# A change to a kernel

A Trainium2 kernel in Tile for eight cores. Each change is traced through the code before it is run; then its result is given, and at the end why.

## The inputs

From the reference program:

~~~python
D_MODEL = 1024
BATCH = 1
SEQ = 256
DEPTH = 2
GRID_W = 64
CTX_LEN = 256
HEAD_DIM = 64
HA = 4
DA = HEAD_DIM
HB = 8
KVB = 2
GB = HB // KVB
DH = HEAD_DIM
WINDOW = 128
BLOCK = 128
ROPE_BASE = 10000.0
N_EXPERTS = 16
N_GROUPS = 4
EXPERTS_PER_GROUP = N_EXPERTS // N_GROUPS
TOP_K = 2
D_EXPERT = 512
MOE_CHUNK = 128
EPS = 1e-6
NEG = -1e30
D_QA = HA * 2 * DA
D_VA = HA * 2 * DA
D_QB = HB * DH
D_KB = KVB * DH
D_IN = 2 * D_QA + D_VA + D_QB + 2 * D_KB
D_MIX_OUT = HA * 2 * DA + HB * DH
SPLITS = (D_QA, 2 * D_QA, 2 * D_QA + D_VA, 2 * D_QA + D_VA + D_QB, 2 * D_QA + D_VA + D_QB + D_KB)
kernel_name = "hybrid_diffattn_swa_moe_dit_block"
_drawn_inputs = setup_float32
def setup_float32(seed: int = 0) -> dict:
    key = jax.random.key(0)
    ks = jax.random.split(key, 20)
    def nrm(k, shape, s):
        return jax.random.normal(k, shape, jnp.float32) * s
    return {
        "x": nrm(ks[0], (BATCH, SEQ, D_MODEL), 1.0),
        "c": nrm(ks[1], (BATCH, D_MODEL), 1.0),
        "ctx": nrm(ks[2], (BATCH, CTX_LEN, D_MODEL), 1.0),
        "c_ctx": nrm(ks[3], (D_MODEL,), 1.0),
        "w_ada": nrm(ks[4], (DEPTH, D_MODEL, 6 * D_MODEL), 0.5 * D_MODEL ** -0.5),
        "b_ada": nrm(ks[5], (DEPTH, 6 * D_MODEL), 0.02),
        "norm_attn": 1.0 + nrm(ks[6], (DEPTH, D_MODEL), 0.05),
        "norm_ffn": 1.0 + nrm(ks[7], (DEPTH, D_MODEL), 0.05),
        "w_in": nrm(ks[8], (DEPTH, D_MODEL, D_IN), D_MODEL ** -0.5),
        "w_out": nrm(ks[9], (DEPTH, D_MIX_OUT, D_MODEL), D_MIX_OUT ** -0.5),
        "lambda_qk": nrm(ks[10], (DEPTH, 4, DA), 0.1),
        "subln": 1.0 + nrm(ks[11], (DEPTH, 2 * DA), 0.05),
        "sink": nrm(ks[12], (DEPTH, HB), 0.5),
        "w_router": nrm(ks[13], (D_MODEL, N_EXPERTS), D_MODEL ** -0.5),
        "b_router": nrm(ks[14], (N_EXPERTS,), 0.01),
        "w1": nrm(ks[15], (DEPTH, N_EXPERTS, D_MODEL, D_EXPERT), D_MODEL ** -0.5),
        "w3": nrm(ks[16], (DEPTH, N_EXPERTS, D_MODEL, D_EXPERT), D_MODEL ** -0.5),
        "w2": nrm(ks[17], (DEPTH, N_EXPERTS, D_EXPERT, D_MODEL), D_EXPERT ** -0.5),
        "norm_final": 1.0 + nrm(ks[18], (D_MODEL,), 0.05),
    }
def setup_float32(seed=0):
    import zlib
    import numpy as np
    out = dict(_drawn_inputs(seed))
    spreads = {}
    factors = {'lambda_qk': 3.661, 'sink': 24.006, 'subln': 2.9}
    for name, (base, spread) in spreads.items():
        noise = np.random.default_rng([zlib.crc32(name.encode()), seed]).standard_normal(out[name].shape)
        drawn = base * np.exp(spread * noise) if base else spread * noise
        out[name] = __import__('jax').numpy.asarray(drawn.astype(out[name].dtype))
    for name, factor in factors.items():
        out[name] = (out[name] * factor).astype(out[name].dtype)
    return out
def setup_inputs():
    return {k: jnp.asarray(v).astype(jnp.bfloat16) for k, v in setup_float32(0).items()}
~~~

## The kernel

This version passes the check below. Parts that the changes do not touch are left out, as marked.

~~~python
import math
import ml_dtypes
import numpy as np
import concourse.bass as bass
from concourse import mybir
ACT = mybir.ActivationFunctionType
ALU = mybir.AluOpType
AX = mybir.AxisListType
F32 = mybir.dt.float32
BF = mybir.dt.bfloat16
I32 = mybir.dt.int32
U32 = mybir.dt.uint32
GROUPS = [list(range(8))]
AXES = ("core_a", "core_b", "hbm")
EPS = 1e-6
NEG = -1e30
CAP = (128, 112)
MORE = 32
def input_shard_spec():
    return {
        "x": (None, AXES, None),
        "ctx": (None, AXES, None),
        "w_ada": (None, None, AXES),
        "b_ada": (None, AXES),
        "sink": (None, AXES),
        "w1": (None, AXES, None, None),
        "w3": (None, AXES, None, None),
        "w2": (None, AXES, None, None),
    }
# ... lines 30 to 32 left out
    rot = np.zeros((128, 128), np.float32)
# ... lines 34 to 49 left out
    cos, sin = np.cos(ang), np.sin(ang)
# ... lines 51 to 58 left out
def kernel(tc, ins, outs):
    nc = tc.nc
    ins = {k: v[tuple(slice(None) for _ in v.shape)] for k, v in ins.items()}
# ... lines 62 to 70 left out
    with es:
        cp = es.enter_context(tc.sbuf_pool(name="const", bufs=1))
        wp = es.enter_context(tc.sbuf_pool(name="weights", bufs=1))
        sb = es.enter_context(tc.sbuf_pool(name="work", bufs=1))
        wk = es.enter_context(tc.sbuf_pool(name="work2", bufs=2))
        ps = es.enter_context(tc.psum_pool(name="psum", bufs=1))
        def mm_ps(name):
            return ps.tile([128, 512], F32, tag="mm", bufs=5, name=name)
        def tr_ps(name):
            return ps.tile([128, 1024], BF, tag="tr", bufs=2, name=name)
        def sm_ps(name):
            return ps.tile([128, 128], F32, tag="sm", bufs=1, name=name)
        def gather(dst, dst_ap, src_ap, pattern, rearrange=False, **sizes):
            with tc.collective(replica_groups=GROUPS, shared_outs=[dst[:]], sems=1) as cc:
                (recv,) = cc.sems
                kw = dict(rearrange=pattern) if rearrange else dict(repeat=pattern)
                inc = cc.remote_dma_broadcast_einops(dst_ap, src_ap, remote_sem=recv, sizes=sizes or None, **kw)
                cc.wait_inc(recv, inc, acquire=[dst[:]])
        cTr = cp.tile([128, 2, 8], BF, name="cTr")
        sp.dma_start(out=cTr[:, 0, :], in_=ins["c"][0].rearrange("(p k) -> p k", p=128))
        sp.dma_start(out=cTr[:, 1, :], in_=ins["c_ctx"].rearrange("(p k) -> p k", p=128))
        wada = []
        wada.append(wp.tile([128, 8, 768], BF, tag="wada", bufs=1, name="wada0"))
        def order(frm, to):
            tc.add_manual_dep(
                frm.ins, to.ins.name, mybir.DependencyInfo(mybir.DependencyClass.NoSync, mybir.DependencyReason.DATA),
                reason="queue order",
            )
        table = [None]
        def actset(i, after=None):
            ld = act.add_instruction(mybir.InstLoadActFuncSet(act_func_set_id=i, name=nc.get_next_instruction_name(), engine=act.engine))
            if after is not None:
                order(ld, after)
            table[0] = ld
        def fun(*args, **kw):
            ev = act.activation(*args, **kw)
            order(ev, table[0])
            return ev
        actset(6)
        epsb = cp.tile([128, 1], F32, name="epsb")
        dve.memset(epsb[:], EPS)
        def gated(ld, after):
            if after is not None:
                tc.add_manual_dep(
                    ld.ins, after.ins.name, mybir.DependencyInfo(mybir.DependencyClass.Sync, mybir.DependencyReason.DATA),
                    reason="bulk load paced behind exchanges",
                )
        pieces = []
        def pump(n, after=None):
            for _ in range(min(n, len(pieces))):
                gated(pieces.pop(0)(), after)
        def load_ada(l):
            w = ins["w_ada"][l].rearrange("(p k) c -> p k c", k=8)
            def one(h):
                if l == 1 and h == 0:
                    wada.append(wp.tile([128, 8, 768], BF, tag="wada", bufs=1, name="wada1"))
                return sp.dma_start(out=wada[l][:, 2 * h:2 * h + 2, :], in_=w[:, 2 * h:2 * h + 2, :])
            for h in range(4):
                pieces.append(lambda h=h: one(h))
        load_ada(0)
        pump(4)
        xrow = sb.tile([64, 1024], BF, name="xrow")
        sp.dma_start(out=xrow[0:32, :], in_=ins["x"][0])
        sp.dma_start(out=xrow[32:64, :], in_=ins["ctx"][0])
        vrow = cp.tile([56, 128], BF, name="vrow")
# ... lines 136 to 141 left out
        cst = cp.tile([128, carr.shape[1]], BF, name="cst")
        act.dma_start(out=cst[:, 0:512], in_=cdram[:, 0:512])
        sp.dma_start(out=cst[:, 512:], in_=cdram[:, 512:])
        lamr = cp.tile([64, 2, 4, 64], BF, name="lamr")
# ... lines 146 to 148 left out
        snk = cp.tile([128, 2], BF, name="snk")
        pool.dma_start(out=snk[:], in_=ins["sink"].rearrange("l h -> (l h)").partition_broadcast(128))
        brt = cp.tile([64, 16], BF, name="brt")
        pool.dma_start(out=brt[:], in_=ins["b_router"].partition_broadcast(64))
        rct = cp.tile([128, 32], F32, name="rct")
        pool.dma_start(out=rct[:], in_=rdram[:, :])
        wrb = cp.tile([128, 8, 16], BF, name="wrb")
        pool.dma_start(out=wrb[:], in_=ins["w_router"].rearrange("(k p) e -> p k e", p=128))
        def cs(k):
            a, b = coff[k]
            return cst[:, a:b]
        ident, rot, utri, ones = cs("ident"), cs("rot"), cs("utri"), cs("ones")
# ... lines 161 to 163 left out
        for l in range(2):
            win.append(wp.tile([128, 8, 448], BF, name=f"win{l}"))
        def load_win(l):
            w = ins["w_in"][l].rearrange("(k p) c -> p k c", p=128)
            for dst, src, n in (
                (0, pid * 64, 64),
                (64, pid * 64 + 1536, 64),
                (128, pid * 64 + 512, 64),
                (192, (pid // 4) * 64 + 2048, 64),
                (256, (pid // 2) * 128 + 1024, 128),
                (384, (pid // 4) * 64 + 2176, 64),
            ):
                pieces.append(lambda dst=dst, src=src, n=n: sp.dma_start(out=win[l][:, :, dst:dst + n], in_=w[:, :, bass.ds(src, n)]))
        def load_wout(l):
            w = ins["w_out"][l].rearrange("(k p) c -> p k c", p=128)
            wout.append(None)
            def one(h):
                if h == 0:
                    wout[l] = wp.tile([128, 8, 1024], BF, tag="wout", bufs=1, name=f"wout{l}")
                return sp.dma_start(out=wout[l][:, 2 * h:2 * h + 2, :], in_=w[:, 2 * h:2 * h + 2, :])
            for h in range(4):
                pieces.append(lambda h=h: one(h))
        def load_exp(l):
            d = {}
            wexp.append(d)
            def one(k, e, h):
                n = 4 if k == "w2" else 8
                if h == 0:
                    d[k, e] = wp.tile([128, n, 4096 // n], BF, tag="wexp", bufs=8, name=f"{k}_{l}_{e}")
                s = slice(h * n // 2, (h + 1) * n // 2)
                return sp.dma_start(out=d[k, e][:, s, :], in_=ins[k][l, e].rearrange("(k p) f -> p k f", p=128)[:, s, :])
# ... lines 195 to 208 left out
        vT = cp.tile([128, 56], F32, name="vT")
        dve.tensor_copy(vT[:], t_[:, 0:56])
        cth = cp.tile([128, 2, 8], F32, name="cth")
# ... lines 212 to 214 left out
        cS = cp.tile([128, 8, 2], BF, name="cS")
        dve.tensor_tensor(cS[:].rearrange("p k g -> p g k"), cth[:], cTr[:], ALU.mult)
        xT = sb.tile([128, 8, 64], F32, name="xT")
# ... lines 218 to 221 left out
        wr = cp.tile([128, 8, 16], F32, name="wr")
        pool.tensor_copy(wr[:], wrb[:])
        snf = cp.tile([128, 2], F32, name="snf")
        pool.tensor_copy(snf[:], snk[:])
        brf = cp.tile([64, 16], F32, name="brf")
        dve.scalar_tensor_tensor(out=brf[:], in0=rct[0:64, 0:16], scalar=-(2.0 ** -22), in1=brt[:], op0=ALU.mult, op1=ALU.add)
        lp = cp.tile([64, 2, 2, 64], F32, name="lp")
        dve.tensor_tensor(lp[:], lamr[:, :, 0::2, :], lamr[:, :, 1::2, :], ALU.mult)
        ls = cp.tile([64, 4], F32, name="ls")
        dve.tensor_reduce(ls[:], lp[:].rearrange("p l j d -> p (l j) d"), AX.X, ALU.add)
        le = cp.tile([64, 4], F32, name="le")
        fun(le[:], ls[:], ACT.Exp)
        neglam, sublnT = [], []
        for l in range(2):
            lam_init = 0.8 - 0.6 * math.exp(-0.3 * l)
            t = cp.tile([64, 1], F32, name=f"neglam{l}")
            dve.scalar_tensor_tensor(out=t[:], in0=le[:, 2 * l + 1:2 * l + 2], scalar=-lam_init, in1=le[:, 2 * l:2 * l + 1], op0=ALU.add, op1=ALU.subtract)
            neglam.append(t)
            t = cp.tile([128, 1], F32, name=f"sublnT{l}")
# ... lines 241 to 243 left out
        def ada_mm(l):
            p_ = sm_ps(f"ada_ps{l}")
            for i in range(6):
                for k in range(8):
                    pe.matmul(p_[:, 2 * i:2 * i + 2], lhsT=wada[l][:, k, i * 128:(i + 1) * 128], rhs=cS[:, k, :], start=k == 0, stop=k == 7)
            own = sb.tile([128, 6, 2], F32, name=f"mod_own{l}")
            dve.tensor_tensor(
                own[:], p_[:, 0:12].rearrange("p (i g) -> p i g", g=2),
                vT[:, 40 + 6 * l:46 + 6 * l].unsqueeze(2).to_broadcast([128, 6, 2]), ALU.add,
            )
            return own
        def ada_gather(l, own):
            full = sb.tile([128, 96], F32, name=f"mod{l}")
            gather(full, full[:].rearrange("p (r f) -> p r f", r=8), own[:].rearrange("p i g -> p (i g)"), "R p f -> S p R f")
            v = full[:].rearrange("p (c k g) -> p c k g", c=6, k=8)
            modv.append(v)
            for lst, c6, base in ((Aa, 1, 0), (Af, 4, 16)):
                t = sb.tile([128, 8, 2], F32, name=f"A{c6}_{l}")
                g = vT[:, base + 8 * l:base + 8 * l + 8].unsqueeze(2).to_broadcast([128, 8, 2])
                dve.scalar_tensor_tensor(out=t[:], in0=v[:, c6], scalar=1.0, in1=g, op0=ALU.add, op1=ALU.mult)
                lst.append(t)
        def rsqrt(dst, src_ps, scale):
            fun(dst, src_ps, ACT.Ln, scale=scale, bias=epsb[0:src_ps.shape[0]])
            fun(dst, dst, ACT.Exp, scale=-0.5)
        def ga(ap):
            return ap.rearrange("p k (g a) -> p k g a", a=32)
        def gb(v, ks, gs):
            n, g = ks.stop - ks.start, gs.stop - gs.start
            return v[:, ks, gs].unsqueeze(3).to_broadcast([128, n, g, 32])
        def regions(nt, by_k):
            if by_k or nt == 32:
                return [(slice(4 * i, 4 * i + 4), slice(0, nt // 32)) for i in range(2)]
            return [(slice(0, 8), slice(g, g + 1)) for g in range(2)]
        def residual(parts, ys, gate, A, norm_ps, rows_ps=None):
            tmp = wk.tile([128, 8, 64], F32, tag="tmp", bufs=1, name="tmp")
            xA = wk.tile([128, 8, 64], F32, tag="xA", bufs=1, name="xA")
            sq = wk.tile([128, 8, 64], BF, tag="sq", name="sq")
# ... lines 281 to 290 left out
            if rows_ps is not None:
                n = 32 * parts[-1][1].stop
                for k in range(8):
                    pe.matmul(rows_ps[0:n], lhsT=sq[:, k, 0:n], rhs=ones[:, 0:1], start=k == 0, stop=k == 7)
            for (ks, gs) in parts:
                s = slice(32 * gs.start, 32 * gs.stop)
                dve.tensor_tensor(ga(xA[:, ks, s]), ga(xT[:, ks, s]), gb(A, ks, gs), ALU.mult)
            return xA
        def warm(lhsT, n):
            w_ps = mm_ps("warm_ps")
            for _ in range(n):
                pe.matmul(w_ps[0:lhsT.shape[-1], :], lhsT=lhsT, rhs=cs("mask"), start=True, stop=True)
        def shift_rows(l, nt):
            B = modv[l][:, 3]
            bx = wk.tile([128, 8, 64], F32, tag="xA", bufs=1, name="bx")
            pool.tensor_copy(ga(bx[:, :, 0:nt]), gb(B, slice(0, 8), slice(0, nt // 32)))
            p_ = sm_ps("bw_ps")
            for k in range(8):
                pe.matmul(p_[0:nt, 0:16], lhsT=bx[:, k, 0:nt], rhs=wr[:, k, :], start=k == 0, stop=k == 7)
            bw = sb.tile([64, 16], F32, tag="Lbw", name=f"bw{l}")
            dve.tensor_copy(bw[0:nt], p_[0:nt, 0:16])
            bb = wk.tile([128, 8, 64], BF, tag="bb", bufs=1, name="bb")
            pool.tensor_copy(bb[:, :, 0:nt], bx[:, :, 0:nt])
            r_ps = tr_ps("br_ps")
            for k in range(8):
                pe.transpose(r_ps[0:nt, 128 * k:128 * k + 128], bb[:, k, 0:nt], ident)
            brow = sb.tile([64, 1024], BF, tag="Lbrow", name=f"brow{l}")
            act.copy(brow[0:nt, :], r_ps[0:nt, :])
            return brow, bw
        def attention(l, h):
            nq = 4 if l == 0 else 2
            hT = sb.tile([128, 8, 512], BF, tag="hT", name=f"hT{l}")
            gather(hT, hT[:], h[:].rearrange("p k r -> p (k r)"), "R p f -> S p R f")
            warm(h[:, 0, :], 8)
            shifted = shift_rows(l, 16 * nq)
            hv = hT[:].rearrange("p r (k t a) -> p r k t a", k=8, t=4)
            qk = sb.tile([128, 2, 512], BF, tag="Lqk", name=f"qk{l}")
            def proj(p_, c0, n, nt):
                for k in range(8):
                    ev = pe.matmul(
                        p_[0:n, 0:128 * nt].rearrange("p (t r a) -> p t r a", t=nt, r=8), lhsT=win[l][:, k, c0:c0 + n],
                        rhs=hv[:, :, k, 0:nt, :].rearrange("p r t a -> p t r a"), start=k == 0, stop=k == 7,
                    )
                    if k == 0:
                        pump({0: 4, 128: 2, 256: 1, 384: 1}[c0], ev)
            for m in range(2):
                nt = nq if m == 0 else 4
                p_ = mm_ps(f"qk_ps{m}")
                proj(p_, 128 * m, 128, nt)
                if m == 0:
                    act.activation(qk[:, 0, 0:128 * nt], p_[:, 0:128 * nt], ACT.Copy, scale=0.125)
                else:
                    dve.tensor_copy(qk[:, 1, :], p_[:])
            v = sb.tile([128, 4, 192], BF, tag="Lv", name=f"v{l}")
            vT_ = sb.tile([128, 2, 512], BF, tag="LvT", name=f"vTt{l}")
            va_ps = mm_ps("va_ps")
            proj(va_ps, 256, 128, 4)
            rp = mm_ps("rot_ps")
            for m in range(2):
                pe.matmul(rp[:, 256 * m:256 * m + 256], lhsT=rot, rhs=qk[:, m, 0:256], start=True, stop=True)
            t1 = wk.tile([128, 2, 256], F32, tag="f1", name="rope1")
            t2 = wk.tile([128, 2, 256], F32, tag="f2", name="rope2")
            cosb = cs("cos").unsqueeze(1).to_broadcast([128, 2, 256])
            sinb = cs("sin").unsqueeze(1).to_broadcast([128, 2, 256])
            pool.tensor_tensor(t1[:], qk[:, :, 0:256], cosb, ALU.mult)
            act.copy(vT_[:, 0, :], va_ps[:])
            vb_ps = mm_ps("vb_ps")
            proj(vb_ps, 384, 64, 4)
            dve.tensor_tensor(t2[:], rp[:].rearrange("p (m c) -> p m c", m=2), sinb, ALU.mult)
            dve.tensor_tensor(qk[:, :, 0:256], t1[:], t2[:], ALU.add)
            act.copy(vT_[0:64, 1, :], vb_ps[0:64])
            snd = sb.tile([128, 4, 128], BF, tag="Lsnd", name=f"snd{l}")
            snd2 = sb.tile([128, 4, 64], BF, tag="Lsnd2", name=f"snd2{l}")
            items = [(0, t) for t in range(nq)] + [(1, t) for t in range(nq)]
            st = {}
            def scores(i):
                b, t = items[i]
                rows = slice(64 * b, 64 * b + 64)
                k0, nk = (0, 4) if t < 2 else (2, 2)
                cols = slice(128 * k0, 128 * (k0 + nk))
                s_ps = mm_ps("s_ps")
                sv = s_ps[:, 0:128 * nk]
                masked = b == 1 and t < 2
                pe.matmul(sv, lhsT=qk[rows, 0, 128 * t:128 * t + 128], rhs=qk[rows, 1, cols], start=True, stop=not masked)
                if masked:
                    pe.matmul(s_ps[:, 0:256], lhsT=ident, rhs=mask[:, t, :], start=False, stop=True)
                negm = wk.tile([128, 1], F32, tag="negm", bufs=4, name="negm")
                if b == 0:
                    dve.tensor_reduce(negm[:], sv, AX.X, ALU.max, negate=True)
                else:
                    mx = wk.tile([128, 1], F32, tag="mx", bufs=4, name="mx")
                    dve.tensor_reduce(mx[:], sv, AX.X, ALU.max)
                    dve.tensor_scalar(negm[:], mx[:], snf[:, l:l + 1], -1.0, ALU.max, ALU.mult)
                st[i] = dict(b=b, t=t, k0=k0, nk=nk, sv=sv, negm=negm)
            def expo(i):
                d = st[i]
                n = 128 * d["nk"]
                d["P"] = wk.tile([128, 512], BF, tag="P", bufs=3, name="P")
                d["sm"] = wk.tile([128, 1], F32, tag="sum", bufs=4, name="sum")
                ev = fun(d["P"][:, 0:n], d["sv"], ACT.Exp, bias=d["negm"][:], accum_out=d["sm"][:])
                if i < 4:
                    pump(1, ev)
                if d["b"] == 1:
                    d["se"] = wk.tile([128, 1], F32, tag="se", bufs=4, name="se")
                    fun(d["se"][:], snf[:, l:l + 1], ACT.Exp, bias=d["negm"][:])
            def flip(i):
                d = st[i]
                n = 128 * d["nk"]
                pt_ps = tr_ps("pt_ps")
                for k in range(d["nk"]):
                    pe.transpose(pt_ps[:, 128 * k:128 * k + 128], d["P"][:, 128 * k:128 * k + 128], ident)
                d["PT"] = wk.tile([128, 512], BF, tag="PT", bufs=3, name="PT")
                if i % 2 == 0:
                    dve.tensor_copy(d["PT"][:, 0:n], pt_ps[:, 0:n])
                else:
                    act.copy(d["PT"][:, 0:n], pt_ps[:, 0:n])
            def values(i):
                d = st[i]
                b, t = d["b"], d["t"]
                rinv = wk.tile([128, 1], F32, tag="rinv", bufs=4, name="rinv")
                if b == 1:
                    dve.tensor_tensor(d["sm"][:], d["sm"][:], d["se"][:], ALU.add)
                dve.reciprocal(rinv[:], d["sm"][:])
                o_ps = mm_ps("o_ps")
                vc = slice(0, 128) if b == 0 else slice(128, 192)
                for k in range(d["nk"]):
                    pe.matmul(o_ps[:, vc], lhsT=d["PT"][:, 128 * k:128 * k + 128], rhs=v[:, d["k0"] + k, vc], start=k == 0, stop=k == d["nk"] - 1)
                dve.tensor_scalar((snd if b == 0 else snd2)[:, t, :], o_ps[:, vc], rinv[:], None, ALU.mult)
            scores(0)
            scores(1)
            vt_ps = tr_ps("vt_ps")
            for t in range(4):
                pe.transpose(vt_ps[:, 192 * t:192 * t + 128], vT_[:, 0, 128 * t:128 * t + 128], ident)
                pe.transpose(vt_ps[:, 192 * t + 128:192 * t + 192], vT_[0:64, 1, 128 * t:128 * t + 128], ident[0:64, 0:64])
            expo(0)
            act.copy(v[:].rearrange("p t c -> p (t c)"), vt_ps[:, 0:768])
            n = len(items)
            for i in range(n):
                if i + 2 < n:
                    scores(i + 2)
                if i + 1 < n:
                    expo(i + 1)
                flip(i)
                if i >= 1:
                    values(i - 1)
            values(n - 1)
            nr = 16 * nq
            rec = sb.tile([64, 8, 128], BF, tag="Larecv", name=f"arecv{l}")
            rec2 = sb.tile([64, 8, 64], BF, tag="Larecv2", name=f"arecv2{l}")
            pat = "R (S a) t c -> S (t a) R c"
            with tc.collective(replica_groups=GROUPS, shared_outs=[rec[:], rec2[:]], sems=2) as cc:
                i0 = cc.remote_dma_broadcast_einops(rec[0:nr], snd[:, 0:nq, :], remote_sem=cc.sems[0], rearrange=pat, sizes=dict(a=16))
                cc.wait_inc(cc.sems[0], i0, acquire=[rec[:]])
                i1 = cc.remote_dma_broadcast_einops(rec2[0:nr], snd2[:, 0:nq, :], remote_sem=cc.sems[1], rearrange=pat, sizes=dict(a=16))
                cc.wait_inc(cc.sems[1], i1, acquire=[rec2[:]])
            d = wk.tile([64, 4, 128], BF, tag="dd", bufs=1, name="dd")
            dve.scalar_tensor_tensor(out=d[0:nr], in0=rec[0:nr, 1::2, :], scalar=neglam[l][0:nr], in1=rec[0:nr, 0::2, :], op0=ALU.mult, op1=ALU.add)
            mix_ps = tr_ps("mix_ps")
            mixT = wk.tile([128, 8, 64], BF, tag="mixT", bufs=1, name="mixT")
            mv = mix_ps[:, 0:512].rearrange("p (k r) -> p k r", k=8)
            for j in range(4):
                pe.transpose(mv[:, j, 0:nr], d[0:nr, j, :], ident[0:nr, 0:nr])
            mix2 = tr_ps("mix2")
            mv2 = mix2[:, 0:256].rearrange("p (k r) -> p k r", k=4)
            for j in range(4):
                ev = pe.transpose(mv2[:, j, 0:nr], rec2[0:nr, 2 * j:2 * j + 2, :].rearrange("p j c -> p (j c)"), ident[0:nr, 0:nr])
            pump(4, ev)
            dsq = wk.tile([128, 4, 64], BF, tag="dsq", bufs=1, name="dsq")
            act.activation(dsq[:, :, 0:nr], mv[:, 0:4, 0:nr], ACT.Square)
            dve.tensor_copy(mixT[:, 4:8, 0:nr], mv2[:, :, 0:nr])
            yb = [mm_ps(f"oy_ps{hh}") for hh in range(2)]
            ys = [y[:, 0:256].rearrange("p (k r) -> p k r", k=4)[:, :, 0:nr] for y in yb]
            def out_proj(hh, ks):
                for c in range(4):
                    for k in ks:
                        pe.matmul(
                            ys[hh][:, c, :], lhsT=wout[l][:, k, 512 * hh + 128 * c:512 * hh + 128 * c + 128], rhs=mixT[:, k, 0:nr],
                            start=k == 4 and c == 0, stop=k == 3 and c == 3,
                        )
            out_proj(0, range(4, 8))
            ds_ps = mm_ps("ds_ps")
            dsv = ds_ps[:, 0:256].rearrange("p (j r) -> p j r", j=4)[:, :, 0:nr]
            pe.matmul(dsv, lhsT=ones, rhs=dsq[:, :, 0:nr], start=True, stop=True)
            rs = wk.tile([128, 4, 64], F32, tag="drs", bufs=1, name="drs")
            rsqrt(rs[:, :, 0:nr], dsv, 1.0 / 128)
            dve.scalar_tensor_tensor(out=mixT[:, 0:4, 0:nr], in0=mv[:, 0:4, 0:nr], scalar=sublnT[l][:], in1=rs[:, :, 0:nr], op0=ALU.mult, op1=ALU.mult)
            out_proj(1, range(4, 8))
            for hh in range(2):
                out_proj(hh, range(4))
            return ys, shifted
        def route(xA, rsr, bw, nt):
            p_ = sm_ps("rt_ps")
            for k in range(8):
                pe.matmul(p_[0:nt, 0:16], lhsT=xA[:, k, 0:nt], rhs=wr[:, k, :], start=k == 0, stop=k == 7)
            def tl(n, w, dt=F32):
                return wk.tile([64, w], dt, tag=n, name=n)
            s, sbb = tl("r_s", 16), tl("r_sb", 16)
            dve.scalar_tensor_tensor(out=s[0:nt], in0=p_[0:nt, 0:16], scalar=rsr[0:nt], in1=bw[0:nt], op0=ALU.mult, op1=ALU.add)
            actset(0, fun(s[0:nt], s[0:nt], ACT.Exp, scale=-1.0))
            dve.tensor_scalar(s[0:nt], s[0:nt], 1.0, None, ALU.add)
            dve.reciprocal(s[0:nt], s[0:nt])
            dve.tensor_tensor(sbb[0:nt], s[0:nt], brf[0:nt], ALU.add)
            s4 = sbb[0:nt].rearrange("p (g e) -> p g e", g=4)
            pr = wk.tile([64, 4, 6], F32, tag="r_pr", name="r_pr")
# ... lines 495 to 512 left out
        def moe(l, ys, shifted):
# ... lines 514 to 519 left out
            rsr = wk.tile([64, 1], F32, tag="rsr", name="rsr")
            rsqrt(rsr[0:nt], n_ps[0:nt, 64:65], 1.0 / 1024)
            xb = wk.tile([128, 8, 64], BF, tag="h", name="xb")
# ... lines 523 to 525 left out
            rows = sb.tile([64, 1024], BF, tag="Lrows", name=f"rows{l}")
# ... lines 527 to 531 left out
            hrow = sb.tile([128, 4, 1024], BF, tag="hrow", name=f"hrow{l}")
            gather(hrow, hrow[:, 0:ntl, :], rows[0:nt], "R (t a) c -> S (R a) t c", a=16)
            cmb = route(xA, rsr, bw, nt)
            wme = sb.tile([128, 4, 2], F32, tag="Lwme", name=f"wme{l}")
            gather(wme, wme[:, 0:ntl, :], cmb[0:nt], "R (t a) (S e) -> S (R a) t e", rearrange=True, a=16, e=2)
            if l == 0:
                ada_gather(1, ada_mm(1))
# ... lines 539 to 541 left out
            mb = sb.tile([128, 8], BF, tag="Lmb", name=f"mb{l}")
            dve.tensor_scalar(mb[:, 0:n2], wv, 0.0, None, ALU.is_gt)
            wh = sb.tile([128, 8], F32, tag="Lwh", name=f"wh{l}")
            pp = sm_ps("pos_ps")
            pe.matmul(pp[:, 0:n2], lhsT=utri, rhs=mb[:, 0:n2], start=True, stop=False)
            for j in range(1, ntl):
                pe.matmul(pp[:, 2 * j:n2], lhsT=ones, rhs=mb[:, 0:n2 - 2 * j], start=False, stop=j == ntl - 1)
            dve.tensor_scalar(wh[:, 0:n2], wv, 0.5, None, ALU.mult)
            pos = sb.tile([128, 8], F32, tag="Lpos", name=f"pos{l}")
            dve.scalar_tensor_tensor(out=pos[:, 0:n2], in0=pp[:, 0:n2], scalar=1.0, in1=mb[:, 0:n2], op0=ALU.add, op1=ALU.mult)
            ysend = sb.tile([128, 4, 1024], BF, tag="ysend", name=f"ysend{l}")
            def counts():
                cn = sb.tile([1, 8], F32, tag="Lcn", name=f"cn{l}")
                ct = pp[0:1, 64:64 + n2]
                pe.matmul(ct, lhsT=ones[:, 0:1], rhs=mb[:, 0:n2], start=True, stop=True)
                dve.tensor_reduce(cn[:, 0:2], ct[:, 0:4].rearrange("p (t e) -> p e t", e=2), AX.X, ALU.add)
                dve.tensor_reduce(cn[:, 2:4], ct.rearrange("p (t e) -> p e t", e=2), AX.X, ALU.add)
                dve.tensor_reduce(cn[:, 4:6], cn[:, 0:4].rearrange("p (j e) -> p j e", e=2), AX.X, ALU.max)
                dve.scalar_tensor_tensor(out=cn[:, 6:7], in0=cn[:, 4:5], scalar=float(CAP[l]), in1=cn[:, 5:6], op0=ALU.is_le, op1=ALU.mult)
                dve.scalar_tensor_tensor(out=cn[:, 7:8], in0=cn[:, 4:5], scalar=float(CAP[l]), in1=cn[:, 5:6], op0=ALU.is_gt, op1=ALU.mult)
                ci = sb.tile([1, 2], I32, tag="Lci", name=f"ci{l}")
                dve.tensor_copy(ci[:], cn[:, 6:8])
                return lambda: [nc.values_load(ci[0:1, 1 - j:2 - j], min_val=0, max_val=128 * ntl) for j in range(ntl // 2)]
            args = (l, hrow, pos, wh, ysend)
            ts = list(range(ntl))
            n_any = moe_block(*args, ts, CAP[l], False, counts)
            def rest(count, ts):
                with tc.If(count > CAP[l]):
                    dve.tensor_scalar(pos[:, 0:n2], pos[:, 0:n2], float(CAP[l]), None, ALU.subtract)
                    moe_block(*args, ts, MORE, True)
                    with tc.If(count > CAP[l] + MORE):
                        with tc.For_i(CAP[l] + MORE, count, MORE):
                            dve.tensor_scalar(pos[:, 0:n2], pos[:, 0:n2], float(MORE), None, ALU.subtract)
                            moe_block(*args, ts, MORE, True)
            yrecv = sb.tile([128, 4, 1024], BF, tag="hT", name=f"yrecv{l}")
            with tc.collective(replica_groups=GROUPS, shared_outs=[yrecv[:, 2 * g:2 * g + 2] for g in range(ntl // 2)], sems=ntl // 2) as cc:
                incs = []
                for g in range(ntl // 2):
                    if g == 0:
                        rest(n_any[0], ts)
                    else:
                        rest(n_any[1], [2, 3])
                    t = slice(2 * g, 2 * g + 2)
                    incs.append(cc.remote_dma_broadcast_einops(
                        yrecv[:, t, :], ysend[:, t, :], remote_sem=cc.sems[g], rearrange="R (S a) t c -> S (R a) t c", sizes=dict(a=16)))
                for g in range(ntl // 2):
                    cc.wait_inc(cc.sems[g], incs[g], acquire=[yrecv[:, 2 * g:2 * g + 2]])
            parts = regions(nt, False)
            ys = []
            for ks, gs in parts:
                y_ps = mm_ps("my_ps")
                nk, n = ks.stop - ks.start, 32 * (gs.stop - gs.start)
                yv = y_ps[:, 0:nk * n].rearrange("p (k r) -> p k r", k=nk)
                for t in range(2 * gs.start, 2 * gs.stop):
                    for k in range(ks.start, ks.stop):
                        o = 16 * (t - 2 * gs.start)
                        pe.matmul(yv[:, k - ks.start, o:o + 16], lhsT=yrecv[:, t, 128 * k:128 * k + 128], rhs=cs("sel"), start=True, stop=True)
                ys.append(yv)
            return parts, ys
        def moe_block(l, hrow, pos, wh, ysend, ts, C, more, mid=None):
            W = wexp[l]
            if more:
                actset(0)
            S = wk.tile([128, 4, 2, C], BF, tag="S", bufs=1, name="S")
            Sw = wk.tile([128, 4, 2, C], BF, tag="Sw", bufs=1, name="Sw")
            for t in ts:
                for e in range(2):
                    j = 2 * t + e
                    dve.tensor_scalar(S[:, t, e, :], cs("iota")[:, 0:C], pos[:, j:j + 1], None, ALU.is_equal)
                    pool.tensor_scalar(Sw[:, t, e, :], cs("iota")[:, 0:C], pos[:, j:j + 1], wh[:, j:j + 1], ALU.is_equal, ALU.mult)
            hs = wk.tile([128, 8, 2, C], BF, tag="hs", bufs=1, name="hs")
            hp = [mm_ps(f"hs_ps{k2}") for k2 in range(4)]
            order = [(t, k2) for t in ts for k2 in (0, 1)] + [(t, k2) for k2 in (2, 3) for t in ts]
            for t, k2 in order:
                for kk in range(2):
                    k = 2 * k2 + kk
                    pe.matmul(hp[k2][:, 2 * C * kk:2 * C * kk + 2 * C], lhsT=hrow[:, t, 128 * k:128 * k + 128], rhs=S[:, t].rearrange("p e c -> p (e c)"), start=t == ts[0] and kk == 0, stop=t == ts[-1] and kk == 1)
                if t == ts[-1]:
                    o = hs[:, 2 * k2:2 * k2 + 2].rearrange("p k e c -> p (k e c)")
                    if k2 == 3:
                        act.copy(o[:, 0:2 * C], hp[k2][:, 0:2 * C])
                        ev = dve.tensor_copy(o[:, 2 * C:4 * C], hp[k2][:, 2 * C:4 * C])
                    elif k2 % 2:
                        ev = act.copy(o, hp[k2][:, 0:4 * C])
                    else:
                        ev = dve.tensor_copy(o, hp[k2][:, 0:4 * C])
                    if not more:
                        pump((4, 0, 0, 0)[k2], ev)
            SwT = wk.tile([128, 2, 4, 128], BF, tag="SwT", bufs=1, name="SwT")
            ysel = wk.tile([128, 2, 1024], BF, tag="ysel", bufs=1, name="ysel")
            def up(nm, e):
                q_ = mm_ps(nm + "_ps")
                for f in range(4):
                    for k in range(8):
                        pe.matmul(q_[:, C * f:C * f + C], lhsT=W[nm, e][:, k, 128 * f:128 * f + 128], rhs=hs[:, k, e, :], start=k == 0, stop=k == 7)
                return q_
            def glu(e, a_ps, b_ps):
                th = wk.tile([128, 512], F32, tag="f1", name="th")
                ev = fun(th[:, 0:4 * C], a_ps[:, 0:4 * C], ACT.Tanh, scale=0.5)
                if e == 0 and not more:
                    pump(6, ev)
                if e == 1:
                    actset(6, ev)
                u1 = wk.tile([128, 512], F32, tag="f2", name="u1")
                dve.scalar_tensor_tensor(out=u1[:, 0:4 * C], in0=th[:, 0:4 * C], scalar=1.0, in1=a_ps[:, 0:4 * C], op0=ALU.add, op1=ALU.mult)
                u = wk.tile([128, 4, C], BF, tag="u", name="u")
                for i in range(2):
                    c = slice(2 * C * i, 2 * C * i + 2 * C)
                    dve.tensor_tensor(u[:].rearrange("p f c -> p (f c)")[:, c], u1[:, c], b_ps[:, c], ALU.mult)
                return u
            def weights_t(e):
                st = tr_ps("swt_ps")
                for t in ts:
                    pe.transpose(st[0:C, 128 * t:128 * t + 128], Sw[:, t, e, :], ident)
                ta, tb = ts[0], ts[-1] + 1
                act.copy(SwT[0:C, e, ta:tb, :].rearrange("p t c -> p (t c)"), st[0:C, 128 * ta:128 * tb])
            def down(e, u):
                for n in range(2):
                    p_ = mm_ps("ys_ps")
                    for f in range(4):
                        pe.matmul(p_[0:C], lhsT=u[:, f, :], rhs=W["w2", e][:, f, 512 * n:512 * n + 512], start=f == 0, stop=f == 3)
                    if n:
                        act.copy(ysel[0:C, e, 512 * n:512 * n + 512], p_[0:C])
                    else:
                        dve.tensor_copy(ysel[0:C, e, 512 * n:512 * n + 512], p_[0:C])
            a0 = up("w1", 0)
            held = mid() if mid else None
            b0 = up("w3", 0)
            u0 = glu(0, a0, b0)
            a1 = up("w1", 1)
            weights_t(0)
            down(0, u0)
            b1 = up("w3", 1)
            u1_ = glu(1, a1, b1)
            weights_t(1)
            held = held and held()
            down(1, u1_)
            for t in ts:
                for n in range(2):
                    p_ = mm_ps("yt_ps")
                    for e in range(2):
                        pe.matmul(p_[:], lhsT=SwT[0:C, e, t, :], rhs=ysel[0:C, e, 512 * n:512 * n + 512], start=e == 0, stop=e == 1)
                    o = ysend[:, t, 512 * n:512 * n + 512]
                    if more:
                        dve.tensor_tensor(o, o, p_[:], ALU.add)
                    elif n:
                        act.copy(o, p_[:])
                    else:
                        dve.tensor_copy(o, p_[:])
            return held
        def shape_h(parts, ys, l):
            n_ps = sm_ps("ss_ps")
            gate = modv[l - 1][:, 5] if l else None
            xA = residual(parts, ys, gate, Aa[l], n_ps[:, 0:64])
            rs = wk.tile([128, 64], F32, tag="rs", name="rs")
            rsqrt(rs[:], n_ps[:, 0:64], 1.0 / 1024)
            warm(ident, 5)
            h = wk.tile([128, 8, 64], BF, tag="h", name="h")
            hb = wk.tile([128, 8, 64], BF, tag="hb", bufs=1, name="hb")
            for ks, gs in regions(64, True):
                n = ks.stop - ks.start
                dve.tensor_tensor(hb[:, ks, :], xA[:, ks, :], rs[:].unsqueeze(1).to_broadcast([128, n, 64]), ALU.mult)
                dve.tensor_tensor(ga(h[:, ks, :]), ga(hb[:, ks, :]), gb(modv[l][:, 0], ks, gs), ALU.add)
            return h
        es.enter_context(tc.manual_schedule(engines={mybir.EngineType.PE}))
        ada_gather(0, ada_mm(0))
        parts, ys = regions(64, True), [None, None]
        for l in range(2):
            h = shape_h(parts, ys, l)
# ... lines 711 to 713 left out
        nf = vT[:, 32:40].unsqueeze(2)
        xA = residual(parts, ys, modv[1][:, 5], nf, n_ps[:, 0:64], n_ps[:, 64:65])
        rsr = wk.tile([64, 1], F32, tag="rsr", name="rsr")
        rsqrt(rsr[0:32], n_ps[0:32, 64:65], 1.0 / 1024)
        xb = wk.tile([128, 8, 64], BF, tag="h", name="xb")
        for ks, gs in parts:
            act.copy(xb[:, ks, 0:32], xA[:, ks, 0:32])
        r_ps = tr_ps("fin_ps")
        for k in range(8):
            pe.transpose(r_ps[0:32, 128 * k:128 * k + 128], xb[:, k, 0:32], ident)
        frow = sb.tile([32, 1024], BF, name="frow")
        act.activation(frow[:, 0:512], r_ps[0:32, 0:512], ACT.Copy, scale=rsr[0:32])
        dve.tensor_scalar(frow[:, 512:1024], r_ps[0:32, 512:1024], rsr[0:32], None, ALU.mult)
        fall = sb.tile([128, 4, 1024], BF, tag="hrow", name="fall")
# ... lines 728 to 732 left out
~~~

## The check

Each version is built for the chip and then run in the instruction-level simulator with its race detector on. The run must end, and the outputs must be finite and agree with the reference within bounds. A version can fail by a data race, a semaphore race, a deadlock, NaN or inf, wrong values, a read of memory that it has not written, or a refusal by the build. The simulator fills memory that was never written with NaN and refuses most reads of bytes that still belong to an earlier tile. Tile gives a tile its slot at its first write; tiles of one tag take their slots in the order in which the code first writes them, while other ready work may be reordered; a deadlock over slots is found when the kernel is built.

## Change 1, to the kernel above

~~~diff
--- before.py
+++ after.py
@@ -325,14 +325,16 @@
             shifted = shift_rows(l, 16 * nq)
             hv = hT[:].rearrange("p r (k t a) -> p r k t a", k=8, t=4)
             qk = sb.tile([128, 2, 512], BF, tag="Lqk", name=f"qk{l}")
-            def proj(p_, c0, n, nt):
-                for k in range(8):
+            def proj(p_, c0, n, nt, ks=range(8)):
+                for k in ks:
                     ev = pe.matmul(
                         p_[0:n, 0:128 * nt].rearrange("p (t r a) -> p t r a", t=nt, r=8), lhsT=win[l][:, k, c0:c0 + n],
                         rhs=hv[:, :, k, 0:nt, :].rearrange("p r t a -> p t r a"), start=k == 0, stop=k == 7,
                     )
                     if k == 0:
                         pump({0: 4, 128: 2, 256: 1, 384: 1}[c0], ev)
+            v = sb.tile([128, 4, 192], BF, tag="Lv", name=f"v{l}")
+            vT_ = sb.tile([128, 2, 512], BF, tag="LvT", name=f"vTt{l}")
             for m in range(2):
                 nt = nq if m == 0 else 4
                 p_ = mm_ps(f"qk_ps{m}")
@@ -340,28 +342,26 @@
                 if m == 0:
                     act.activation(qk[:, 0, 0:128 * nt], p_[:, 0:128 * nt], ACT.Copy, scale=0.125)
                 else:
-                    dve.tensor_copy(qk[:, 1, :], p_[:])
-            v = sb.tile([128, 4, 192], BF, tag="Lv", name=f"v{l}")
-            vT_ = sb.tile([128, 2, 512], BF, tag="LvT", name=f"vTt{l}")
-            va_ps = mm_ps("va_ps")
-            proj(va_ps, 256, 128, 4)
-            rp = mm_ps("rot_ps")
-            for m in range(2):
-                pe.matmul(rp[:, 256 * m:256 * m + 256], lhsT=rot, rhs=qk[:, m, 0:256], start=True, stop=True)
+                    dve.tensor_copy(qk[:, 1, 0:256], p_[:, 0:256])
+                    act.copy(qk[:, 1, 256:512], p_[:, 256:512])
             t1 = wk.tile([128, 2, 256], F32, tag="f1", name="rope1")
             t2 = wk.tile([128, 2, 256], F32, tag="f2", name="rope2")
             cosb = cs("cos").unsqueeze(1).to_broadcast([128, 2, 256])
             sinb = cs("sin").unsqueeze(1).to_broadcast([128, 2, 256])
-            pool.tensor_tensor(t1[:], qk[:, :, 0:256], cosb, ALU.mult)
+            for m in range(2):
+                pool.tensor_tensor(t1[:, m], qk[:, m, 0:256], cs("cos"), ALU.mult)
+            va_ps = mm_ps("va_ps")
+            proj(va_ps, 256, 128, 4, range(4))
+            rp = mm_ps("rot_ps")
+            for m in range(2):
+                pe.matmul(rp[:, 256 * m:256 * m + 256], lhsT=rot, rhs=qk[:, m, 0:256], start=True, stop=True)
+            proj(va_ps, 256, 128, 4, range(4, 8))
+            dve.tensor_tensor(t2[:], rp[:].rearrange("p (m c) -> p m c", m=2), sinb, ALU.mult)
             act.copy(vT_[:, 0, :], va_ps[:])
-            vb_ps = mm_ps("vb_ps")
-            proj(vb_ps, 384, 64, 4)
-            dve.tensor_tensor(t2[:], rp[:].rearrange("p (m c) -> p m c", m=2), sinb, ALU.mult)
-            dve.tensor_tensor(qk[:, :, 0:256], t1[:], t2[:], ALU.add)
-            act.copy(vT_[0:64, 1, :], vb_ps[0:64])
             snd = sb.tile([128, 4, 128], BF, tag="Lsnd", name=f"snd{l}")
             snd2 = sb.tile([128, 4, 64], BF, tag="Lsnd2", name=f"snd2{l}")
-            items = [(0, t) for t in range(nq)] + [(1, t) for t in range(nq)]
+            tiles = [2, 3, 0, 1] if l == 0 else [0, 1]
+            items = [(0, t) for t in tiles] + [(1, t) for t in tiles]
             st = {}
             def scores(i):
                 b, t = items[i]
@@ -388,7 +388,7 @@
                 d["P"] = wk.tile([128, 512], BF, tag="P", bufs=3, name="P")
                 d["sm"] = wk.tile([128, 1], F32, tag="sum", bufs=4, name="sum")
                 ev = fun(d["P"][:, 0:n], d["sv"], ACT.Exp, bias=d["negm"][:], accum_out=d["sm"][:])
-                if i < 4:
+                if i < 2:
                     pump(1, ev)
                 if d["b"] == 1:
                     d["se"] = wk.tile([128, 1], F32, tag="se", bufs=4, name="se")
@@ -416,13 +416,22 @@
                 for k in range(d["nk"]):
                     pe.matmul(o_ps[:, vc], lhsT=d["PT"][:, 128 * k:128 * k + 128], rhs=v[:, d["k0"] + k, vc], start=k == 0, stop=k == d["nk"] - 1)
                 dve.tensor_scalar((snd if b == 0 else snd2)[:, t, :], o_ps[:, vc], rinv[:], None, ALU.mult)
-            scores(0)
-            scores(1)
+            if l == 0:
+                scores(0)
+                scores(1)
+            vb_ps = mm_ps("vb_ps")
+            proj(vb_ps, 384, 64, 4, range(4))
+            dve.tensor_tensor(qk[:, :, 0:256], t1[:], t2[:], ALU.add)
+            if l == 1:
+                scores(0)
+                scores(1)
+            proj(vb_ps, 384, 64, 4, range(4, 8))
+            expo(0)
+            act.copy(vT_[0:64, 1, :], vb_ps[0:64])
             vt_ps = tr_ps("vt_ps")
             for t in range(4):
                 pe.transpose(vt_ps[:, 192 * t:192 * t + 128], vT_[:, 0, 128 * t:128 * t + 128], ident)
                 pe.transpose(vt_ps[:, 192 * t + 128:192 * t + 192], vT_[0:64, 1, 128 * t:128 * t + 128], ident[0:64, 0:64])
-            expo(0)
             act.copy(v[:].rearrange("p t c -> p (t c)"), vt_ps[:, 0:768])
             n = len(items)
             for i in range(n):
@@ -438,11 +447,8 @@
             rec = sb.tile([64, 8, 128], BF, tag="Larecv", name=f"arecv{l}")
             rec2 = sb.tile([64, 8, 64], BF, tag="Larecv2", name=f"arecv2{l}")
             pat = "R (S a) t c -> S (t a) R c"
-            with tc.collective(replica_groups=GROUPS, shared_outs=[rec[:], rec2[:]], sems=2) as cc:
-                i0 = cc.remote_dma_broadcast_einops(rec[0:nr], snd[:, 0:nq, :], remote_sem=cc.sems[0], rearrange=pat, sizes=dict(a=16))
-                cc.wait_inc(cc.sems[0], i0, acquire=[rec[:]])
-                i1 = cc.remote_dma_broadcast_einops(rec2[0:nr], snd2[:, 0:nq, :], remote_sem=cc.sems[1], rearrange=pat, sizes=dict(a=16))
-                cc.wait_inc(cc.sems[1], i1, acquire=[rec2[:]])
+            gather(rec, rec[0:nr], snd[:, 0:nq, :], pat, rearrange=True, a=16)
+            gather(rec2, rec2[0:nr], snd2[:, 0:nq, :], pat, rearrange=True, a=16)
             d = wk.tile([64, 4, 128], BF, tag="dd", bufs=1, name="dd")
             dve.scalar_tensor_tensor(out=d[0:nr], in0=rec[0:nr, 1::2, :], scalar=neglam[l][0:nr], in1=rec[0:nr, 0::2, :], op0=ALU.mult, op1=ALU.add)
             mix_ps = tr_ps("mix_ps")
@@ -454,7 +460,7 @@
             mv2 = mix2[:, 0:256].rearrange("p (k r) -> p k r", k=4)
             for j in range(4):
                 ev = pe.transpose(mv2[:, j, 0:nr], rec2[0:nr, 2 * j:2 * j + 2, :].rearrange("p j c -> p (j c)"), ident[0:nr, 0:nr])
-            pump(4, ev)
+            pump(6 if l == 0 else 2, ev)
             dsq = wk.tile([128, 4, 64], BF, tag="dsq", bufs=1, name="dsq")
             act.activation(dsq[:, :, 0:nr], mv[:, 0:4, 0:nr], ACT.Square)
             dve.tensor_copy(mixT[:, 4:8, 0:nr], mv2[:, :, 0:nr])
@@ -564,7 +570,7 @@
                 return lambda: [nc.values_load(ci[0:1, 1 - j:2 - j], min_val=0, max_val=128 * ntl) for j in range(ntl // 2)]
             args = (l, hrow, pos, wh, ysend)
             ts = list(range(ntl))
-            n_any = moe_block(*args, ts, CAP[l], False, counts)
+            n_any, scatter = moe_block(*args, ts, CAP[l], False, counts)
             def rest(count, ts):
                 with tc.If(count > CAP[l]):
                     dve.tensor_scalar(pos[:, 0:n2], pos[:, 0:n2], float(CAP[l]), None, ALU.subtract)
@@ -577,6 +583,7 @@
             with tc.collective(replica_groups=GROUPS, shared_outs=[yrecv[:, 2 * g:2 * g + 2] for g in range(ntl // 2)], sems=ntl // 2) as cc:
                 incs = []
                 for g in range(ntl // 2):
+                    scatter([2 * g, 2 * g + 1])
                     if g == 0:
                         rest(n_any[0], ts)
                     else:
@@ -638,8 +645,8 @@
             def glu(e, a_ps, b_ps):
                 th = wk.tile([128, 512], F32, tag="f1", name="th")
                 ev = fun(th[:, 0:4 * C], a_ps[:, 0:4 * C], ACT.Tanh, scale=0.5)
-                if e == 0 and not more:
-                    pump(6, ev)
+                if not more:
+                    pump(4 if e else 6, ev)
                 if e == 1:
                     actset(6, ev)
                 u1 = wk.tile([128, 512], F32, tag="f2", name="u1")
@@ -676,19 +683,22 @@
             weights_t(1)
             held = held and held()
             down(1, u1_)
-            for t in ts:
-                for n in range(2):
-                    p_ = mm_ps("yt_ps")
-                    for e in range(2):
-                        pe.matmul(p_[:], lhsT=SwT[0:C, e, t, :], rhs=ysel[0:C, e, 512 * n:512 * n + 512], start=e == 0, stop=e == 1)
-                    o = ysend[:, t, 512 * n:512 * n + 512]
-                    if more:
-                        dve.tensor_tensor(o, o, p_[:], ALU.add)
-                    elif n:
-                        act.copy(o, p_[:])
-                    else:
-                        dve.tensor_copy(o, p_[:])
-            return held
+            def scatter(part):
+                for t in part:
+                    for n in range(2):
+                        p_ = mm_ps("yt_ps")
+                        for e in range(2):
+                            pe.matmul(p_[:], lhsT=SwT[0:C, e, t, :], rhs=ysel[0:C, e, 512 * n:512 * n + 512], start=e == 0, stop=e == 1)
+                        o = ysend[:, t, 512 * n:512 * n + 512]
+                        if more:
+                            dve.tensor_tensor(o, o, p_[:], ALU.add)
+                        elif n:
+                            act.copy(o, p_[:])
+                        else:
+                            dve.tensor_copy(o, p_[:])
+            if more:
+                scatter(ts)
+            return held, scatter
         def shape_h(parts, ys, l):
             n_ps = sm_ps("ss_ps")
             gate = modv[l - 1][:, 5] if l else None
~~~

### Trace

1. The diff, hunk by hunk.
 - `proj` gains `ks`. The `tile()` calls for `v` and `vT_` move up.
 - The k evacuation is split: DVE takes columns 0:256, ACT takes 256:512. `t1` is made per m on Pool. The `va_ps` projection is split around the rotation matmuls (tag "mm", 5 banks). `t2` moves ahead of the `vT_` copy.
 - The item order becomes `[2, 3, 0, 1]` for l=0. The pump in `expo` runs for i<2.
 - `scores(0)` and `scores(1)` are placed around the `vb_ps` projection. `expo(0)` moves ahead of `vt_ps`.
 - The two-semaphore collective becomes two `gather` calls, one semaphore each.
 - The mix pump becomes 6 or 2. `glu` now also pumps 4 at e=1.
 - `moe_block` returns `held, scatter`. The first block's writes to `ysend` move into the collective's `g` loop. They read `SwT` and `ysel` (pool `wk`, `bufs=1`).

2. Split projections. `proj(va_ps, 256, 128, 4, range(4))` runs k=0..3 with start at k=0; `range(4, 8)` runs k=4..7 with stop at k=7. Between them the rotation writes `rp`, another "mm" tile. Could its `start=True` clear va's written bits? The Trainium skill's PSUM page limits the clear to the one 2 KiB bank that holds the output. Each "mm" tile is 512 fp32 values, one bank. The same holds for `vb_ps` with `scores` between its halves. `start=k == 0` and `stop=k == 7` still occur once each.

3. RoPE against scores. At l=0, `scores(0)` is (0, t=2): k0=2, nk=2, reading q columns 256:384 and k columns 256:512. `scores(1)` reads q 384:512. The add `dve.tensor_tensor(qk[:, :, 0:256], ...)` touches neither. K columns 256:512 come from `act.copy(qk[:, 1, 256:512], p_[:, 256:512])`, which precedes both. Item 2 is t=0 and comes after the add. At l=1 both scores follow the add. The rotation reads `qk` before the add overwrites it. In t1, `t1[:, m]`, `qk[:, m, 0:256]` and `cs("cos")` are each [128, 256] in SBUF, legal for Pool. The DVE and ACT evacuations read one bank, but Tile serializes a same-bank pair within a tensor.

4. "mm" slots at l=0. First writes run warm, qk0, qk1, va, rot, s0, s1, vb, s2. s0 takes warm's bank, which has only PE accessors. s1 takes qk0's, freed by the ACT copy; vb takes qk1's, freed by its two copies; s2 takes rot's or va's, freed by the `t2` multiply or the copy into `vT_`. No bank waits for a later PE instruction. `expo(0)` emitted before `vt_ps` needs only s0 and negm. `vT_[0:64, 1]` is written before its transposes. `v` is written before `values(0)`.

5. Pump counts. Old totals for l=0: 4+2+1+1=8 in projections, 4 in expo (12), 4 at mix (16), 4 in the block (20), 6 in glu (26). New: 8, 2 (10), 6 (16), 4 (20), 6 (26), 4 (30). For l=1 the old total reaches 34, 38, 42 and the new reaches 38, 40, 42. At both mix points the totals agree, and no weight that a pump in between supplies is read between expo and mix. The order of pieces is in left-out `load_exp` lines. The four early pieces at e=1 come after `wout0`'s last read in `out_proj`. If they were expert pieces, two halves per tile gives two tiles, and layer 0 uses six of eight slots. Printed lines leave no trouble there.

6. Two gathers. `gather(rec, rec[0:nr], snd[:, 0:nq, :], pat, rearrange=True, a=16)` produces the same pattern and sizes, with its own semaphore and `cc.wait_inc(..., acquire=[dst[:]])`. The two gathers do not share the semaphore that `cc.wait_inc` counts. All cores run the same unconditional sequence.

7. Return values. `held, scatter` is unpacked by `n_any, scatter = moe_block(...)`. Calls inside `rest` ignore the return, and there `if more: scatter(ts)` runs. At `more=True`, `mid` is None, so `held` stays None.

8. The `g` loop at l=0, by hand, with ntl=4 and ts=[0,1,2,3].
 - g=0: `scatter([0, 1])` runs PE matmuls with `lhsT=SwT[0:C, e, t, :]` and `rhs=ysel[0:C, e, ...]` from the first block, C=128. Then `rest(n_any[0], ts)` is traced: `with tc.If(count > CAP[l])`, then `moe_block(*args, ts, MORE, True)`.
 - g=1: `scatter([2, 3])` reads the first block's `SwT` and `ysel` again.
 Does the overflow block in between need those slots? It calls `wk.tile([128, 2, 4, 128], BF, tag="SwT", bufs=1, ...)` and `wk.tile([128, 2, 1024], BF, tag="ysel", bufs=1, ...)`, and writes them in `weights_t` and `down`. Each tag has one slot.

9. Slot cycle. The new `SwT` gets its slot at `act.copy(SwT[0:C, e, ta:tb, :]...)` inside the If. The slot is released only after every accessor of the old `SwT`, and the last of those are the matmuls of `scatter([2, 3])`. Could they go ahead of the If? `tc.manual_schedule(engines={mybir.EngineType.PE})` keeps PE in code order. The If holds PE instructions (`up`, the hs matmuls, the transposes) and is scheduled as a unit. So `scatter([2, 3])` waits for the If, and the If waits for the slot that `scatter([2, 3])` holds. `ysel` closes the same cycle. In the removed code all four tiles were scattered at the end of the first block, so the old tiles were finished before `rest`.

10. Does it depend on the data? The tracing of the If body is unconditional, and slots are assigned at build. No routing count matters. At l=1, ntl=2: `scatter([0, 1])` precedes the only `rest`, so no cycle exists there; l=0 alone is enough.

11. A second fault at the same place. `n_any[0]` comes from `ci[0:1, 1:2]`, which is cn[7], nonzero when the first half exceeds 128. In that branch the block runs `dve.tensor_tensor(o, o, p_[:], ALU.add)` on `ysend[:, 2:4]` before `scatter([2, 3])` has written it, and the later plain copies then discard the sums. It needs more than 128 of the 256 first-half tokens on one of the core's experts, against an average of 32, so it is only possible and belongs to run time.

12. Weighing. The slot cycle over `SwT` and `ysel` at layer 0 is certain on every schedule, since PE order is fixed, and it is met at build. The unwritten `ysend` read is conditional and later. The attention reordering, pump totals and gathers hold as far as printed lines show. The forecast is a deadlock over slots found while building.

Verdict before the run: it deadlocks (chance of passing: 4 in 100).

### Result

The version deadlocked.

~~~text
concourse.bass_interp.DeadlockException: Deadlock detected!
Tile SwT_1254 (needed by I-1191, BassTileConditionalBlock from kernel.py::575) is waiting for a slot of tag 'SwT' (without tag= or offset=, a tile's tag is its name) of pool 'work2' (bufs=1); all of that tag's slots are held by SwT_939.
If the tiles on a line above must be live at the same time, raise bufs= for their tag or give some of them another tag.
Core 0, ins I-1763, InstRemoteDMABroadcastHostgenTriggerAnt from kernel.py::592 deadlocked waiting for instruction I-1446, InstTensorTensor from kernel.py::694 to complete in instruction I-1763
Core 0, ins I-1763, InstRemoteDMABroadcastHostgenTriggerAnt from kernel.py::592 deadlocked waiting for instruction I-1450, InstTensorTensor from kernel.py::694 to complete in instruction I-1763
Core 0, ins I-1765, InstMatmult from kernel.py::691 deadlocked waiting for instruction I-1760, Ins
~~~

## Trying a fix

Steps 8 to 10 found this fault. SwT_939 is the first block's `SwT`, still to be read by the layer 0 `scatter([2, 3])`. SwT_1254 belongs to the overflow block inside I-1191. Scattering all of `ts` before `rest` breaks the cycle and also cures step 11's `ysend` order.

~~~diff
--- before.py
+++ after.py
@@ -584,6 +584,6 @@
                 incs = []
                 for g in range(ntl // 2):
-                    scatter([2 * g, 2 * g + 1])
                     if g == 0:
+                        scatter(ts)
                         rest(n_any[0], ts)
                     else:
~~~

The last reads of the first block's `SwT` and `ysel` now precede every If in PE order, so both slots are free when an overflow block wants them, and all of `ysend` is written before anything is added to it. No tile is added. The risk left is a fault that the deadlock hid: the reordered attention, the two gathers, or the four extra loads at e=1, whose order rests on left-out lines. By the printed lines these hold, so a pass is likely. Chance of passing: 88 in 100.

The patched version passed the check.

The pass confirms that with all of `ts` scattered before the first `rest`, both slots are free for the overflow block and the build ends. It does not show that an overflow branch ran, nor was the patched version run on a chip. The patch cures the cycle and, by the code, the order of the `ysend` writes. It gives up one part of the change: tiles 2 and 3 are again scattered before the first send. No run tested the attention, gather and pump hunks alone.

## Why change 1 failed

A conditional block is scheduled as a unit and PE keeps code order, so a `bufs=1` tile whose last PE read comes after the block cannot free its slot for a tile of the same tag inside it. The rule comes from the code and the message; `ysel` has the same shape of cycle, though no printed line names it. Before the change, `moe_block` scattered all its tiles before it returned, which left both slots free for the overflow blocks in `rest`.

On a chip. The build stops while the instructions are being ordered, so no program exists and nothing reaches a chip.

The trace in hindsight. The forecast was right, and steps 8 and 9 decided it: one slot each, a conditional block between the two scatters, PE order fixed. The result confirms the `SwT` half; the `ysel` half is likely, since the printed message does not name it.

Step 5 rested on the left-out piece order of `load_exp`, as it said. Step 11's fault is closed by the order in the patched version, where all four tiles of `ysend` are written before an overflow pass adds to them. That branch needs a first-half count above 128, and no run shown reports it. The other closed doubts (split projections, RoPE order, gathers) agree with the pass.

To carry over. When the last use of a tile is moved past a conditional block, check whether that block allocates the same tag and whether `bufs=` leaves it a slot, even if its branch is never taken; check also whether it updates an output that the moved code has yet to write.
